# A change to a kernel

A Trainium2 kernel in Tile for eight cores. Each change is traced through the code before it is run; then its result is given, and at the end why.

## The inputs

From the reference program:

~~~python
D_MODEL = 1024
BATCH = 1
SEQ = 512
DEPTH = 1
CHUNK = 64
N_META = 16
META_PAD = CHUNK - N_META
Q_BLOCK = 128
FOX_HEADS = 8
FOX_HEAD_DIM = 64
FOX_WIDTH = FOX_HEADS * FOX_HEAD_DIM
GDN_HEADS = 8
GDN_HEAD_DIM = 64
GDN_WIDTH = GDN_HEADS * GDN_HEAD_DIM
GDN_CONV = 4
D_FF = 2816
FFN_CONV = 3
IN_SPLITS = (3 * FOX_WIDTH, FOX_HEADS, 3 * GDN_WIDTH, GDN_WIDTH, GDN_HEADS, GDN_HEADS, 2 * D_MODEL)
IN_WIDTH = 3 * FOX_WIDTH + FOX_HEADS + 4 * GDN_WIDTH + 2 * GDN_HEADS + 2 * D_MODEL
RMS_EPS = 1e-6
NEG_INF = -1e30
kernel_name = "hybrid_fox_gdn_convffn_meta"
_first_inputs = setup_float32
_narrow_inputs = setup_float32
~~~

The reference program's inputs, by name, type and shape, before any split over the cores:

~~~text
x: bfloat16 [1, 512, 1024]
meta_tokens: bfloat16 [16, 1024]
w_in: bfloat16 [1, 1024, 5656]
fgt_bias: bfloat16 [1, 8]
gdn_conv_w: bfloat16 [1, 4, 1536]
gdn_a_log: bfloat16 [1, 8]
gdn_dt_bias: bfloat16 [1, 8]
gdn_norm_w: bfloat16 [1, 64]
gate_bias: bfloat16 [1, 2048]
w_branch_fox: bfloat16 [1, 512, 1024]
w_branch_gdn: bfloat16 [1, 512, 1024]
w_out: bfloat16 [1, 1024, 1024]
norm_mix_w: bfloat16 [1, 1024]
norm_ffn_w: bfloat16 [1, 1024]
ffn_w_up: bfloat16 [1, 1024, 5632]
ffn_conv_w: bfloat16 [1, 3, 5632]
ffn_conv_b: bfloat16 [1, 5632]
ffn_w_down: bfloat16 [1, 2816, 1024]
norm_final_w: bfloat16 [1024]
~~~

## The kernel

This version passes the check below. Parts that the changes do not touch are left out, as marked.

~~~python
import numpy as np
import ml_dtypes
from concourse import mybir
import concourse.bass as bass
BF = mybir.dt.bfloat16
F = mybir.dt.float32
AF = mybir.ActivationFunctionType
OP = mybir.AluOpType
GROUPS = [list(range(8))]
EPS = 1e-6
NEG = -1e30
P = 106
NB = 5
T = P * NB
HALF = [(0, 3), (3, 2)]
KA = 6
LEVELS = (2, 4, 8, 16, 32, 64)
def input_shard_spec():
    return {}
def _consts():
    i = np.arange(128)
    p, f = i[:, None], i[None, :]
# ... lines 23 to 39 left out
def kernel(tc, ins, outs, dbg=None):
    nc = tc.nc
    out = outs[0]
    V, S, G, PE, SP = nc.vector, nc.scalar, nc.gpsimd, nc.tensor, nc.sync
# ... lines 44 to 48 left out
    with tc.sbuf_pool(name="sb", bufs=1) as sb, tc.sbuf_pool(name="wk", bufs=2) as wk, \
            tc.psum_pool(name="pp", bufs=6) as pp, tc.psum_pool(name="pq", bufs=1) as pq:
        def ps(shape, dt=F, name="ps"):
            return pp.tile(shape, dt, tag="ps", name=name)
        def mm(o, l, r, start=True, stop=True):
            PE.matmul(o, l, r, start=start, stop=stop, skip_group_check=True)
        x = ins["x"][0]
        meta = ins["meta_tokens"]
        w_in = ins["w_in"][0]
        identb_t = sb.tile([128, 128], BF, name="identb")
        cb = sb.tile([128, cb_np.shape[1]], BF, name="cb")
        cfb = sb.tile([128, 384], BF, name="cfb")
        identf_t = sb.tile([128, 128], F, name="identf")
        cf = sb.tile([128, 384], F, name="cf")
        S.dma_start(out=identb_t[:], in_=ci_d[:, :])
        junkA = sb.tile([128, 1024], BF, name="junkA")
        wz = sb.tile([128, 128], BF, name="wz")
        V.memset(wz[:], 0.0)
        xt = [sb.tile([P, 1024], BF, name=f"xt{b}") for b in range(NB)]
# ... lines 68 to 73 left out
        prowm = sb.tile([8, 128], BF, name="prowm")
        S.dma_start(out=prowm[:], in_=ins["norm_mix_w"][0].rearrange("(k p) -> k p", p=128))
        prow = sb.tile([32, 192], BF, name="prow")
        V.memset(prow[:], 0.0)
        def wload(name, cols):
            n = sum(c[1] for c in cols)
            t = sb.tile([128, 8, n], BF, name=name)
            o = 0
            for off, c in cols:
                SP.dma_start(out=t[:, :, o:o + c], in_=w_in[:, bass.ds(off, c)].rearrange("(k p) c -> p k c", p=128))
                o += c
            return t
        w_gqk = wload("w_gqk", [(pid * 64 + 1544, 64), (pid * 64 + 1544 + 512, 64)])
        w_nat = wload("w_nat", [(pid + 3592, 1), (pid + 3600, 1), (pid + 1536, 1), (pid * 64 + 3080, 64), (pid * 64 + 1024, 64)])
        hs = sb.tile([128, 4], BF, name="hs")
# ... lines 89 to 97 left out
        nw = sb.tile([128, 64], BF, name="nw")
        SP.dma_start(out=nw[:], in_=ins["gdn_norm_w"][0:1, :].partition_broadcast(128))
        xown = sb.tile([66, 1024], BF, name="xown")
        for hf in range(2):
# ... lines 102 to 105 left out
        w_gate = [[sb.tile([128, 4, 1024], BF, name=f"w_gate{i}{kh}", tag=f"big{2 * i + kh}") for kh in range(2)] for i in range(2)]
# ... lines 107 to 109 left out
        w_br = []
        for nm in ("w_branch_fox", "w_branch_gdn"):
            t = sb.tile([128, 4, 1024], BF, name=nm)
            SP.dma_start(out=t[:], in_=ins[nm][0].rearrange("(p e) c -> p e c", e=4))
            w_br.append(t)
        w_o = [sb.tile([128, 4, 1024], BF, name=f"w_o{kh}") for kh in range(2)]
        for k in range(0, 8, 2):
            SP.dma_start(out=w_o[k // 4][:, k % 4:k % 4 + 2], in_=ins["w_out"][0][k * 128:(k + 2) * 128].rearrange("(k p) c -> p k c", p=128))
        w_up = [sb.tile([128, 8, 352], BF, name=f"w_up{g}") for g in range(2)]
# ... lines 119 to 121 left out
        KR = [128, 128, 96]
        prow2 = sb.tile([24, 128], BF, name="prow2")
# ... lines 124 to 130 left out
        w_dn = sb.tile([128, 3, 1024], BF, name="w_dn")
        SP.dma_start(out=w_dn[:, 0:2], in_=ins["ffn_w_down"][0][bass.ds(pid * 352, 256), :].rearrange("(k p) c -> p k c", p=128))
        SP.dma_start(out=w_dn[0:96, 2], in_=ins["ffn_w_down"][0][bass.ds(pid * 352 + 256, 96), :])
        wfb = sb.tile([128, 256], BF, name="wfb")
# ... lines 135 to 137 left out
        identb = identb_t[:]
# ... lines 139 to 142 left out
        esel = cb[0:64, 1152:1600]
# ... lines 144 to 148 left out
        onesf = sb.tile([128, 128], F, name="onesf")
        V.memset(onesf[:], 1.0)
        onesb = sb.tile([128, 1], BF, name="onesb")
        V.memset(onesb[:], 1.0)
        nhalf = sb.tile([128, 8], F, name="nhalf")
        V.memset(nhalf[:], -0.5)
        phalf = sb.tile([128, 8], F, name="phalf")
        V.memset(phalf[:], 0.5)
        cst = sb.tile([128, 4], F, name="cst")
        V.memset(cst[:, 1:2], 1.0)
        junkV = sb.tile([128, 1024], BF, name="junkV")
        hTa = [sb.tile([128, KA, n * P], BF, name=f"hTa{h}") for h, (b0, n) in enumerate(HALF)]
        hTb = [sb.tile([128, 8 - KA, n * P], BF, name=f"hTb{h}") for h, (b0, n) in enumerate(HALF)]
        def hTk(h, k):
            return hTa[h][:, k] if k < KA else hTb[h][:, k - KA]
        ss = [sb.tile([P, n], F, name=f"ss{h}") for h, (b0, n) in enumerate(HALF)]
        rstd = [sb.tile([P, n], F, name=f"rstd{h}") for h, (b0, n) in enumerate(HALF)]
        rbc = [sb.tile([128, n * P], F, name=f"rbc{h}") for h, (b0, n) in enumerate(HALF)]
        mixw_t = sb.tile([128, 8], F, name="mixw")
        mixw = mixw_t[:]
        def mixload():
            ptm = ps([128, 8], BF, "ptm")
            PE.transpose(ptm[:], prowm[:], identb[0:8, 0:8])
            V.tensor_copy(mixw_t[:], ptm[:])
        def blk(h, j):
            b = HALF[h][0] + j
            p = ps([128, KA, P], BF, "xT")
            p2 = ps([128, 8 - KA, P], BF, "xT2")
            for k in range(8):
                PE.transpose(p[:, k] if k < KA else p2[:, k - KA], xt[b][:, k * 128:(k + 1) * 128], identb[0:P, 0:P])
            V.tensor_tensor(hTa[h][:, :, j * P:(j + 1) * P], p[:, 0:KA], mixw[:, 0:KA].unsqueeze(2).to_broadcast([128, KA, P]), OP.mult)
            for k in range(KA, 8):
                S.activation(hTb[h][:, k - KA, j * P:(j + 1) * P], p2[:, k - KA], AF.Copy, scale=mixw[:, k:k + 1])
        def sqs(h, j):
            b = HALF[h][0] + j
            acc = ss[h][:, j:j + 1]
            if b % 2 == 0:
                S.activation(junkA[0:P, :], xt[b][:], AF.Square, accum_out=acc)
            else:
                V.tensor_tensor_reduce(junkV[0:P, :], xt[b][:], xt[b][:], 1.0, 0.0, OP.mult, OP.add, acc)
        def stat(h):
            n = HALF[h][1]
            V.tensor_scalar(ss[h][:], ss[h][:], 1.0 / 1024, EPS, OP.mult, OP.add)
            G.tensor_tensor(rstd[h][:], ss[h][:], nhalf[0:P, 0:n], OP.pow)
        def rbcs(h):
            n = HALF[h][1]
            pr = ps([128, n * P], F, "pr")
            for j in range(n):
                mm(pr[:, j * P:(j + 1) * P], rstd[h][:, j:j + 1].to_broadcast([P, 128]), identf[0:P, 0:P])
            S.copy(rbc[h][:], pr[:])
        def proj(w, h, M, lo=0):
            n = HALF[h][1] * P
            p = ps([128, n], F, "proj")
            for k in range(8):
                mm(p[lo:lo + M], w[:, k, :], hTk(h, k), start=k == 0, stop=k == 7)
            return p
        uqk = [sb.tile([128, 3 + n * P], BF, name=f"uqk{h}") for h, (b0, n) in enumerate(HALF)]
        uvq = [sb.tile([128, 3 + n * P], BF, name=f"uvq{h}") for h, (b0, n) in enumerate(HALF)]
        V.memset(uqk[0][:, 0:3], 0.0)
        V.memset(uvq[0][:, 0:3], 0.0)
        def evac(u, h, p):
            n = HALF[h][1] * P
            V.tensor_tensor(u[h][:, 3:3 + n], p[:], rbc[h][:], OP.mult)
            if h == 0:
                V.tensor_copy(u[1][:, 0:3], u[0][:, 3 * P:3 * P + 3])
        nall = sb.tile([P, NB, 131], F, name="nall")
        znat = nall[:, :, 3:67]
        vnat = sb.tile([P, NB, 64], BF, name="vnat")
        fba = nall
        def nat(h):
            b0, n = HALF[h]
            for j in range(n):
                b = b0 + j
                p = ps([P, 131], F, "nat")
                for k in range(8):
                    mm(p[:], hTk(h, k)[:, j * P:(j + 1) * P], w_nat[:, k, :], start=k == 0, stop=k == 7)
                V.tensor_scalar(nall[:, b], p[:], rstd[h][:, j:j + 1], None, OP.mult)
        hsf = sb.tile([128, 4], F, name="hsf")
        y = sb.tile([P, NB, 2], F, name="y")
        e1 = sb.tile([P, NB, 2], F, name="e1")
        A_ = sb.tile([128, 1], F, name="A_")
        beta = sb.tile([P, NB], F, name="beta")
        sp = sb.tile([P, NB, 2], F, name="sp")
        g = sb.tile([P, NB], F, name="g")
        spf = sb.tile([P, NB], F, name="spf")
        def soft():
            V.tensor_scalar(y[:, :, 0], fba[:, :, 2], hsf[0:P, 0:1], -1.0, OP.add, OP.mult)
            V.tensor_scalar(y[:, :, 1], fba[:, :, 1], hsf[0:P, 2:3], None, OP.add)
            S.activation(e1[:], y[:], AF.Abs)
            S.activation(e1[:], e1[:], AF.Exp, scale=-1.0)
            S.activation(A_[:], hsf[:, 3:4], AF.Exp)
            S.activation(beta[:], fba[:, :, 0], AF.Tanh, scale=0.5)
            S.activation(e1[:], e1[:], AF.Ln, bias=cst[0:P, 1:2])
        def soft1():
            V.scalar_tensor_tensor(sp[:], y[:], 0.0, e1[:], OP.max, OP.add)
            V.tensor_scalar(g[:], sp[:, :, 1], A_[0:P], -1.0, OP.mult, OP.mult)
            for h, (b0, n) in enumerate(HALF):
                V.tensor_tensor(gl_[h][:], stril[0:P, 0:P].unsqueeze(1).to_broadcast([P, n, P]),
                                g[:, b0:b0 + n].unsqueeze(2).to_broadcast([P, n, P]), OP.mult)
            G.tensor_scalar(beta[:], beta[:], 0.5, 0.5, OP.mult, OP.add)
            G.tensor_copy(spf[:], sp[:, :, 0])
        pgs = []
        def decay_mm():
            pg = ps([P, 2, NB], F, "pg")
            mm(pg[:, 0], triu[0:P, 0:P], g[:])
            mm(pg[:, 1], onesf[0:P, 0:P], g[:])
            pgs.append(pg)
        ge = sb.tile([P, 3, NB], F, name="ge")
        e = sb.tile([P, 3, NB], F, name="e")
        def decay():
            pg = pgs[0]
            V.tensor_copy(ge[:, 0], pg[:, 0])
            V.tensor_copy(ge[:, 2], pg[:, 1])
            V.tensor_tensor(ge[:, 1], ge[:, 2], ge[:, 0], OP.subtract)
            S.activation(e[:], ge[:], AF.Exp)
        DT = [sb.tile([P, n, P], F, name=f"DT{h}") for h, (b0, n) in enumerate(HALF)]
        gl_ = [sb.tile([P, n, P], F, name=f"gl{h}") for h, (b0, n) in enumerate(HALF)]
        def dts(h):
            b0, n = HALF[h]
            W = ps([P, n, P], F, "W")
            mm(W[:], identb[0:P, 0:P], maskT[0:P, 0:P].unsqueeze(1).to_broadcast([P, n, P]), True, False)
            for i in range(n):
                mm(W[:, i], gl_[h][:, i], triu[0:P, 0:P], False, i == n - 1)
            return lambda: S.activation(DT[h][:], W[:], AF.Exp)
        par = sb.tile([128, 8], F, name="par")
        cdq = [sb.tile([128, 128], BF, name=f"cdq{j}") for j in range(4)]
        cdv = [sb.tile([64, 64], BF, name=f"cdv{j}") for j in range(4)]
        def cwts():
            pt = ps([128, 2, 4], BF, "pt")
            PE.transpose(pt[:, 0], prow[0:4, 0:128], identb[0:4, 0:4])
            PE.transpose(pt[0:64, 1], prow[0:4, 128:192], identb[0:4, 0:4])
            V.tensor_copy(par[:, 0:4], pt[:, 0])
            V.tensor_copy(par[0:64, 4:8], pt[0:64, 1])
            for j in range(4):
                V.tensor_scalar(cdq[j][:], identb, par[:, j:j + 1], None, OP.mult)
            for j in range(4):
                S.activation(cdv[j][:], identb[0:64, 0:64], AF.Copy, scale=par[0:64, 4 + j:5 + j])
        kvT = [sb.tile([128, n * P], BF, name=f"kvT{h}") for h, (b0, n) in enumerate(HALF)]
        qT = [sb.tile([64, n * P], BF, name=f"qT{h}") for h, (b0, n) in enumerate(HALF)]
        sqk = [sb.tile([64, n * P], BF, name=f"sqk{h}") for h, (b0, n) in enumerate(HALF)]
        sqq = [sb.tile([64, n * P], BF, name=f"sqq{h}") for h, (b0, n) in enumerate(HALF)]
        def conv(h, kv):
            n = HALF[h][1] * P
            if kv:
# ... lines 293 to 297 left out
                d, M = kvT[h], 128
            else:
                p = ps([64, n], F, "convq")
                for j in range(4):
                    mm(p[:], cdq[j][:, 0:64], uqk[h][:, j:j + n], j == 0, j == 3)
                d, M = qT[h], 64
            th = wk.tile([128, 3 * P], F, name="th")
            def fin_():
                S.activation(th[0:M, 0:n], p[:], AF.Tanh, scale=0.5)
                V.scalar_tensor_tensor(d[:], th[0:M, 0:n], 1.0, p[:], OP.add, OP.mult)
                if kv:
                    V.tensor_tensor(sqk[h][:], d[0:64], d[0:64], OP.mult)
                else:
                    S.activation(sqq[h][:], d[0:64], AF.Square)
            return fin_
        zs = sb.tile([P, NB, 64], F, name="zs")
        nwf = sb.tile([128, 64], F, name="nwf")
        dd = [dict(), dict()]
        def gdn(h):
            b0, n = HALF[h]
            r = dd[h]
            def t_(shape, dt, name):
                return sb.tile(shape, dt, name=f"{name}_{h}")
            def ck(t, i):
                return t[:, i * P:(i + 1) * P]
            def bcm(m):
                return m[0:P, 0:P].unsqueeze(1).to_broadcast([P, n, P])
            css = ps([P, 2, 4], F, "css")
            for i in range(n):
                mm(css[:, 0, i:i + 1], ck(sqk[h], i), onesb[0:64, :])
            KK = ps([P, n, P], F, "KK")
# ... lines 329 to 332 left out
            kn = t_([P, n], F, "kn")
            V.tensor_scalar(kn[:], css[:, 0, 0:n], 4e-6, None, OP.add)
            V.reciprocal(c[:], kn[:])
            V.tensor_tensor(c[:], c[:], beta[:, b0:b0 + n], OP.mult)
            yield
            NT = t_([P, n, P], BF, "NT")
# ... lines 339 to 341 left out
            for i in range(n):
                PE.transpose(pn[:, i], ck(kvT[h], i), identb)
            U = wk.tile([P, n, P], BF, name=f"U{h}")
            V.tensor_tensor(U[:], NT[:], bcm(m1T), OP.mult)
            V.tensor_tensor(U[:], U[:], bcm(identb), OP.add)
            NmT = []
            for li in range(6):
                t = t_([P, n, P], BF, f"NmT{li}")
                (V if li < 2 else G).tensor_tensor(t[:], NT[:], bcm(mT[li]), OP.mult)
                NmT.append(t)
            G.tensor_tensor(kn[:], kn[:], phalf[0:P, 0:n], OP.pow)
            yield
            pT0 = ps([P, n, P], BF, "pT0")
            for i in range(n):
                PE.transpose(pT0[:, i], U[:, i], identb[0:P, 0:P])
            Tt = wk.tile([P, n, P], BF, name=f"T{h}")
            S.copy(Tt[:], pT0[:])
            yield
            kvn = t_([P, n, 128], BF, "kvn")
            S.copy(kvn[:], pn[:])
            for li in range(6):
                pX = ps([P, n, P], F, "pX")
                for i in range(n):
                    mm(pX[:, i], NmT[li][:, i], Tt[:, i])
                X = wk.tile([P, n, P], BF, name=f"X{h}")
                if h == 0:
                    V.tensor_copy(X[:], pX[:])
                else:
                    S.copy(X[:], pX[:])
                yield
                last = li == 5
# ... lines 373 to 375 left out
                if not last:
                    pT = ps([P, n, P], F, "pT")
                    mm(pT[:], identb[0:P, 0:P], Tt[:], True, False)
                    for i in range(n):
                        mm(pT[:, i], U[:, i], X[:, i], False, i == n - 1)
                    Tt = wk.tile([P, n, P], BF, name=f"T{h}")
                    S.copy(Tt[:], pT[:])
                Un = wk.tile([P, n, P], BF, name=f"U{h}")
                V.tensor_tensor(Un[:], pU[:], U[:], OP.add)
                U = Un
                if li == 0:
                    rhs = t_([P, n, 128], BF, "rhs")
                    kt = t_([P, n, 64], BF, "kt")
                    ce = t_([P, 3, n], F, "ce")
                    V.tensor_scalar(ce[:, 0], kn[:], 0.5, None, OP.mult)
                    V.tensor_scalar(ce[:, 1], e[:, 0, b0:b0 + n], -1.0, None, OP.mult)
                    V.tensor_tensor(ce[:, 2], c[:], e[:, 1, b0:b0 + n], OP.mult)
                    def bce(i):
                        return ce[:, i].unsqueeze(2).to_broadcast([P, n, 64])
                    G.tensor_tensor(rhs[:, :, 0:64], kvn[:, :, 64:128], bce(0), OP.mult)
                    G.tensor_tensor(rhs[:, :, 64:128], kvn[:, :, 0:64], bce(1), OP.mult)
                    G.tensor_tensor(kt[:], kvn[:, :, 0:64], bce(2), OP.mult)
                if li == 3:
                    KQ = ps([P, n, P], F, "KQ")
                    for i in range(n):
                        mm(KQ[:, i], ck(kvT[h], i)[0:64], ck(qT[h], i))
                    AT = t_([P, n, P], BF, "AT")
                    for i in range(n):
                        V.scalar_tensor_tensor(AT[:, i], KQ[:, i], c[:, i:i + 1], DT[h][:, i], OP.mult, OP.mult)
                if li == 4:
# ... lines 406 to 408 left out
                    qe = t_([P, n], F, "qe")
                    V.tensor_scalar(qe[:], css[:, 0:n], 64e-6, 64 * 4e-12, OP.mult, OP.add)
                if last:
                    r["U"] = U
# ... lines 413 to 417 left out
            if h == 0:
                V.tensor_copy(vk[:], pv[:])
            else:
                S.copy(vk[:], pv[:])
            yield
            pM = ps([64, n, 64], F, "pM")
            for i in range(n):
                mm(pM[:, i], vk[:, i, 64:128], kt[:, i], True, False)
                mm(pM[:, i], cdI[:, b0 + i], identb[0:64, 0:64], False, True)
            pB = ps([64, n, 64], F, "pB")
            for i in range(n):
                mm(pB[:, i], kt[:, i], vk[:, i, 0:64])
            MT = t_([64, n, 64], BF, "MT")
            S.copy(MT[:], pM[:])
            Bs = t_([64, n, 64], F, "Bs")
            V.tensor_copy(Bs[:], pB[:])
            r.update(AT=AT, qe=qe, Bs=Bs, MT=MT, vk=vk)
            yield
        qd = [sb.tile([64, n, P], F, name=f"qd{h}", tag=f"gl{h}") for h, (b0, n) in enumerate(HALF)]
        cdI = sb.tile([64, NB, 64], BF, name="cdI")
        def qdec(h):
            b0, n = HALF[h]
            p = ps([64, n, P], F, "Vp")
            for i in range(n):
                mm(p[:, i], g[:, b0 + i:b0 + i + 1].to_broadcast([P, 64]), triu[0:P, 0:P])
            S.activation(qd[h][:], p[:], AF.Exp)
            V.tensor_tensor(qd[h][:], qd[h][:], qT[h][:].rearrange("p (n t) -> p n t", n=n), OP.mult)
        def qmat(h):
            b0, n = HALF[h]
            r = dd[h]
            pQ = ps([64, n, P], F, "pQ")
            for i in range(n):
                mm(pQ[:, i], r["vk"][:, i, 64:128], r["AT"][:, i])
            QM = sb.tile([64, n, P], BF, name=f"QM_{h}")
            V.tensor_tensor(QM[:], pQ[:], qd[h][:], OP.add)
            r["QM"] = QM
        onf = sb.tile([P, NB, 64], BF, name="onf")
        fk = sb.tile([128, T], BF, name="fk")
        nc8 = sb.tile([P, T], F, name="nc8")
        def slots(dst, src):
            pot = ps([64, T], BF, "pot")
            for b in range(NB):
                PE.transpose(pot[:, b * P:(b + 1) * P], src[:, b], identb[0:P, 0:P])
            V.tensor_copy(dst[:, :, 0:64].rearrange("p s (h t) -> p h s t", h=2), pot[:, 16:528].rearrange("p (h s t) -> p h s t", h=2, s=8))
            V.tensor_copy(dst[:, :, 64:66], pot[:, 14:16].unsqueeze(1).to_broadcast([64, 8, 2]))
        def a2a(dst, src):
            with tc.collective(replica_groups=GROUPS, shared_outs=[dst[:]], sems=1) as cc:
                inc = cc.remote_dma_broadcast_einops(dst[:], src[:], remote_sem=cc.sems[0], rearrange="R (d e) S f -> S (R d) e f", sizes={"e": 4})
                cc.wait_inc(cc.sems[0], inc, acquire=[dst[:]])
        osl = [sb.tile([64, 8, 66], BF, name=f"osl{i}") for i in range(2)]
        orc = [sb.tile([128, 4, 66], BF, name=f"orc{i}") for i in range(2)]
        pre = sb.tile([P, NB], F, name="pre")
        def fkp(h):
            b0, n = HALF[h]
            p = proj(w_fk, h, 64, 64)
            V.tensor_tensor(fk[64:128, b0 * P:(b0 + n) * P], p[64:128], rbc[h][64:128], OP.mult)
        def prefix():
            G.memset(pre[:, 0:1], 0.0)
            for b in range(4):
                G.tensor_tensor(pre[:, b + 1:b + 2], pre[:, b:b + 1], spf[:, b:b + 1], OP.add)
        def csum(h):
            b0, n = HALF[h]
            pc = ps([P, n, P], F, "pc")
            for i in range(n):
                mm(pc[:, i], spf[:, b0 + i:b0 + i + 1].to_broadcast([P, P]), triu[0:P, 0:P], True, False)
                mm(pc[:, i], pre[:, b0 + i:b0 + i + 1].to_broadcast([P, P]), onesf[0:P, 0:P], False, True)
            S.activation(nc8[:, b0 * P:(b0 + n) * P], pc[:].rearrange("p n t -> p (n t)"), AF.Copy, scale=8.0)
        def foxb(b):
            h = 0 if b < 3 else 1
            j = b - HALF[h][0]
            nk = (b + 1) * P
            lq = uvq[h][64:128, 3 + j * P:3 + (j + 1) * P]
            pieces = [(0, nk)] if nk <= 512 else [(0, 4 * P), (4 * P, P)]
            s2 = wk.tile([P, T], F, name="s2")
            mx = wk.tile([P, 2], F, name="mx")
            for pi, (k0, w) in enumerate(pieces):
                sp_ = pq.tile([128, 512], F, name="S_", tag="S_") if pi == 0 else ps([128, 512], F, "S_2")
                dg = k0 + w == nk
                mm(sp_[0:P, 0:w], lq, fk[64:128, k0:k0 + w], True, not dg)
                if dg:
                    mm(sp_[0:P, w - P:w], identb[0:P, 0:P], foxm[0:P, 0:P], False, True)
                V.tensor_tensor_reduce(s2[:, k0:k0 + w], sp_[0:P, 0:w], nc8[:, k0:k0 + w], 0.125, -3e38, OP.add, OP.max, mx[:, pi:pi + 1])
            if len(pieces) > 1:
                V.tensor_tensor(mx[:, 0:1], mx[:, 0:1], mx[:, 1:2], OP.max)
            V.tensor_scalar(mx[:, 0:1], mx[:, 0:1], -1.0, None, OP.mult)
            yield
            pb = wk.tile([P, T], BF, name="pb")
            lsum = wk.tile([P, 1], F, name="lsum")
            S.activation(pb[:, 0:nk], s2[:, 0:nk], AF.Exp, bias=mx[:, 0:1], accum_out=lsum[:])
            yield
            V.reciprocal(lsum[:], lsum[:])
            pP = ps([P, NB, P], BF, "pP")
            for jj in range(b + 1):
                PE.transpose(pP[:, jj], pb[:, jj * P:(jj + 1) * P], identb[0:P, 0:P])
            PT = wk.tile([P, NB, P], BF, name="PT")
            S.copy(PT[:, 0:b + 1], pP[:, 0:b + 1])
            yield
            pO = ps([P, 64], F, "pO")
            for jj in range(b + 1):
                mm(pO[:], PT[:, jj], vnat[:, jj], jj == 0, jj == b)
            S.activation(onf[:, b], pO[:], AF.Copy, scale=lsum[:])
            yield
        def foxy():
            for q in range(2):
                py = ps([128, 4, 66], F, "pyf")
                for k in range(4):
                    for ee in range(4):
                        mm(py[:, k], w_br[0][:, ee, (q * 4 + k) * 128:(q * 4 + k + 1) * 128], orc[0][:, ee], ee == 0, ee == 3)
                V.scalar_tensor_tensor(mf[q][:], gth[0][:, q * 4:q * 4 + 4], 1.0, py[:], OP.add, OP.mult)
                yield
        mf = [sb.tile([128, 4, 66], F, name=f"mf{q}") for q in range(2)]
        gth = [sb.tile([128, 8, 66], F, name=f"gth{gi}") for gi in range(2)]
        parl = sb.tile([128, 32], F, name="parl")
        ffnw = parl[:, 8:16]
        gb = sb.tile([128, 16], F, name="gb")
        hTo = sb.tile([128, 8, 66], BF, name="hTo")
        def gates_pre():
            so_ = sb.tile([66, 1], F, name="sown")
            S.activation(junkA[0:66, :], xown[:], AF.Square, accum_out=so_[:])
            V.tensor_scalar(so_[:], so_[:], 1.0 / 1024, EPS, OP.mult, OP.add)
            G.tensor_tensor(so_[:], so_[:], nhalf[0:66, 0:1], OP.pow)
            V.tensor_scalar(nwf[:], nw[:], 0.5, None, OP.mult)
            zt = sb.tile([P, NB, 64], F, name="zt", tag="junkV")
            S.activation(zt[:], znat, AF.Tanh, scale=0.5)
            V.scalar_tensor_tensor(zs[:], zt[:], 1.0, znat, OP.add, OP.mult)
            G.tensor_tensor(zs[:], zs[:], nwf[0:P].unsqueeze(1).to_broadcast([P, NB, 64]), OP.mult)
            yield
            ptl = ps([128, 32], BF, "ptl")
            PE.transpose(ptl[:], prow[:, 0:128], identb[0:32, 0:32])
            V.tensor_copy(parl[:], ptl[:])
            xnf = sb.tile([66, 1024], F, name="xnf")
            V.tensor_scalar(xnf[:], xown[:], so_[:], None, OP.mult)
            V.tensor_scalar(gb[:], parl[:, 16:32], 0.5, None, OP.mult)
            yield
            for q in range(2):
                p = ps([128, 4, 66], F, "xoT")
                for k in range(4):
                    PE.transpose(p[:, k], xnf[:, (q * 4 + k) * 128:(q * 4 + k + 1) * 128], identf[0:66, 0:66])
                V.tensor_tensor(hTo[:, q * 4:q * 4 + 4], p[:], mixw[:, q * 4:q * 4 + 4].unsqueeze(2).to_broadcast([128, 4, 66]), OP.mult)
                yield
        def gates():
            for q in range(4):
# ... lines 560 to 566 left out
                for k4 in range(4):
                    cc_ = q * 4 + k4
                    S.activation(gth[cc_ // 8][:, cc_ % 8], p[:, k4], AF.Tanh, scale=0.5, bias=gb[:, cc_:cc_ + 1])
                yield
        def chain(*gs):
            for g_ in gs:
                yield from g_
        ga = gdn(0)
        gb_ = gdn(1)
        gt = gates()
        fy = foxy()
        gp = gates_pre()
        l1 = chain(foxb(0), foxb(2), foxb(4))
        l2 = chain(foxb(1), foxb(3))
        done = set()
        def step(s):
            if id(s) in done:
                return
            try:
                next(s)
            except StopIteration:
                done.add(id(s))
        ET = mybir.EngineType
        with tc.manual_schedule(engines={ET.PE, ET.Activation, ET.DVE, ET.Pool}):
            pw_ = pq.tile([128, 512], F, name="pw_", tag="pw_")
            def warm(c):
                for i in range(c):
                    mm(pw_[:].rearrange("p (a b) -> p a b", a=4), wz[:], wz[:].unsqueeze(1).to_broadcast([128, 4, 128]), True, True)
            warm(7)
            mixload()
            blk(0, 0)
            sqs(0, 0)
            sqs(0, 1)
            blk(0, 1)
            warm(1)
            blk(0, 2)
            sqs(0, 2)
            warm(1)
            blk(1, 0)
            blk(1, 1)
# ... lines 607 to 625 left out
            evac(uvq, 1, pa1)
            f0 = conv(0, True)
            f1 = conv(1, True)
            soft1()
            prefix()
# ... lines 631 to 633 left out
            f1()
            warm(1)
            step(ga)
            step(gb_)
            d0()
            f2 = conv(0, False)
            step(ga)
            d1()
            step(gb_)
            f2()
            f3 = conv(1, False)
            decay_mm()
            f3()
# ... lines 647 to 652 left out
            step(gp)
            rnd = 0
            for b in range(NB):
                G.tensor_scalar(cdI[:, b], identb[0:64, 0:64], e[0:64, 2, b:b + 1], None, OP.mult)
            sent = []
            def fox_send():
                if id(l1) in done and id(l2) in done and not sent:
                    sent.append(1)
                    slots(osl[0], onf)
                    a2a(orc[0], osl[0])
            while "U" not in dd[0] or "U" not in dd[1]:
                step(ga)
                step(gb_)
                if rnd == 0:
                    csum(0)
                    csum(1)
                step(gp)
                if rnd >= 2:
                    step(l1)
# ... lines 672 to 680 left out
            S0 = sb.tile([64, NB, 64], BF, name="Sst")
            og = sb.tile([P, NB, 64], BF, name="og")
            V.tensor_copy(S0[:, 1], dd[0]["Bs"][:, 0])
            def scan(i):
                r = dd[0 if i < 3 else 1]
                ii = i if i < 3 else i - 3
                pS = ps([64, 64], F, "pS")
                mm(pS[:], r["MT"][:, ii], S0[:, i])
                V.tensor_tensor(S0[:, i + 1], pS[:], r["Bs"][:, ii], OP.add)
            def outp(h):
                b0, n = HALF[h]
                r = dd[h]
                po = ps([P, n, 64], F, "po")
                for i in range(n):
                    b = b0 + i
                    mm(po[:, i], r["AT"][:, i], r["vk"][:, i, 0:64], True, b == 0)
                    if b:
                        mm(po[:, i], r["QM"][:, i], S0[:, b], False, True)
                yield
                o2 = sb.tile([P, n, 64], F, name=f"o2{h}", tag=f"DT{h}")
                S.activation(o2[:], po[:], AF.Square)
                o_ = sb.tile([P, n, 64], F, name=f"o_{h}", tag=f"rbc{h}")
                V.tensor_tensor(o_[:], po[:], zs[:, b0:b0 + n], OP.mult)
                so = sb.tile([P, n], F, name=f"so{h}")
                V.reduce_sum(so[:], o2[:], axis=mybir.AxisListType.X)
                V.scalar_tensor_tensor(so[:], so[:], 1.0 / 64, r["qe"][:], OP.mult, OP.add)
                G.tensor_tensor(so[:], so[:], nhalf[0:P, 0:n], OP.pow)
                yield
                V.tensor_tensor(og[:, b0:b0 + n], o_[:], so[:].unsqueeze(2).to_broadcast([P, n, 64]), OP.mult)
                yield
            oA, oB = outp(0), outp(1)
# ... lines 712 to 727 left out
                step(l1)
                step(l2)
            fox_send()
            step(oA)
            for _ in range(60):
                step(gt)
            step(oB)
            slots(osl[1], og)
            warm(4)
        a2a(orc[1], osl[1])
        with tc.manual_schedule(engines={ET.PE, ET.Activation, ET.DVE, ET.Pool}):
            for _ in range(3):
                step(fy)
            warm(2)
        h2f = [sb.tile([128, 8, 258], BF, name=f"h2f{hf}", tag=f"big{hf}") for hf in range(2)]
        rec = [sb.tile([128, 8, 256], BF, name=f"rec{hf}", tag=f"big{2 + hf}") for hf in range(2)]
        mr = [sb.tile([128, 4, 66], BF, name=f"mr{q}") for q in range(2)]
        for q in range(2):
            py = ps([128, 4, 66], F, "pyg")
            for k in range(4):
                for ee in range(4):
                    mm(py[:, k], w_br[1][:, ee, (q * 4 + k) * 128:(q * 4 + k + 1) * 128], orc[1][:, ee], ee == 0, ee == 3)
            mg = sb.tile([128, 4, 66], F, name=f"mg{q}")
            V.scalar_tensor_tensor(mg[:], gth[1][:, q * 4:q * 4 + 4], 1.0, py[:], OP.add, OP.mult)
            V.tensor_tensor(mr[q][:], mg[:], mf[q][:], OP.add)
        ev = [sb.tile([128, 8, 256], BF, name="ev0", tag="w_branch_fox")] + [sb.tile([64, 8, 256], BF, name=f"ev{1 + i}", tag=("w_branch_gdn", "hTa0")[i]) for i in range(2)]
        with tc.collective(replica_groups=GROUPS, shared_outs=[t[:] for t in h2f + rec + ev], sems=7) as cc, \
                tc.manual_schedule(engines={ET.PE, ET.Activation, ET.DVE, ET.Pool}):
            h1 = sb.tile([66, 1024], F, name="h1", tag="xnf")
            h1h = sb.tile([66, 1024], BF, name="h1h", tag="xt0")
            h1l = sb.tile([64, 1024], BF, name="h1l", tag="xt1")
            s1 = sb.tile([66, 2], F, name="s1")
            pws = []
            for c in range(2):
                p = ps([66, 512], F, "pw")
                for k in range(8):
                    mm(p[:], mr[k // 4][:, k % 4], w_o[k // 4][:, k % 4, c * 512:(c + 1) * 512], k == 0, k == 7)
                cs = slice(c * 512, (c + 1) * 512)
                V.scalar_tensor_tensor(h1[:, cs], p[:], 0.5, xown[:, cs], OP.mult, OP.add)
                S.activation(junkA[0:66, 0:512], h1[:, cs], AF.Square, scale=1.0 / 32, accum_out=s1[:, c:c + 1])
                (S.copy if c == 0 else V.tensor_copy)(h1h[:, cs], h1[:, cs])
            warm(2)
            ph = ps([128, 8, 66], BF, "ph")
            for k in range(8):
                PE.transpose(ph[:, k], h1h[:, k * 128:(k + 1) * 128], identb[0:66, 0:66])
            warm(3)
            r1 = sb.tile([66, 1], F, name="r1")
            V.scalar_tensor_tensor(r1[:], s1[:, 0:1], EPS, s1[:, 1:2], OP.add, OP.add)
            r2 = sb.tile([66, 1], F, name="r2")
            G.tensor_tensor(r2[:], r1[:], nhalf[0:66, 0:1], OP.pow)
            hw_ = sb.tile([128, 8, 66], F, name="hw_", tag="junkV")
            V.tensor_tensor(hw_[:], ph[:], ffnw.unsqueeze(2).to_broadcast([128, 8, 66]), OP.mult)
            prr = ps([128, 66], F, "prr")
            mm(prr[:], r2[:].to_broadcast([66, 128]), identf[0:66, 0:66])
            h2s = [sb.tile([128, 8, 34 - 2 * hf], BF, name=f"h2s{hf}") for hf in range(2)]
            V.tensor_tensor(h2s[0][:, :, 0:32], hw_[:, :, 0:32], prr[:, 0:32].unsqueeze(1).to_broadcast([128, 8, 32]), OP.mult)
            V.tensor_tensor(h2s[0][:, :, 32:34], hw_[:, :, 64:66], prr[:, 64:66].unsqueeze(1).to_broadcast([128, 8, 2]), OP.mult)
            V.tensor_tensor(h2s[1][:], hw_[:, :, 32:64], prr[:, 32:64].unsqueeze(1).to_broadcast([128, 8, 32]), OP.mult)
            V.tensor_copy(h2f[0][:, :, 0:2], h2s[0][:, :, 32:34])
            for hf in range(2):
                inc = cc.remote_dma_broadcast_einops(h2f[hf][:, :, 2:258], h2s[hf][:, :, 0:32], remote_sem=cc.sems[hf], repeat="R p k f -> S p k (R f)")
                cc.wait_inc(cc.sems[hf], inc, acquire=[h2f[hf][:]])
            V.tensor_tensor(h1l[:], h1[0:64], h1h[0:64], OP.subtract)
            pt2 = ps([128, 32], BF, "pt2")
            PE.transpose(pt2[:, 0:24], prow2[:], identb[0:24, 0:24])
            par2 = sb.tile([128, 24], F, name="par2")
            S.copy(par2[:], pt2[:, 0:24])
            tot = pq.tile([128, 2, 256], F, name="tot", tag="S_")
            mm(tot[:].rearrange("p a (b c) -> p (a b) c", b=2), wz[:], wz[:].unsqueeze(1).to_broadcast([128, 4, 128]), True, False)
            for src in (h1h, h1l):
                warm(2)
                for hf in range(2):
                    lo = hf * 224 + 96
                    for q in range(4):
                        mm(tot[:, hf], esel[:, lo - 32 * q:lo + 128 - 32 * q], src[0:64, q * 256:(q + 1) * 256], False, False)
            V.tensor_copy(h2f[1][:, :, 0:2], h2f[0][:, :, 256:258])
            actT = [[sb.tile([128, 256], BF, name=f"actT{k}{hf}") for hf in range(2)] for k in range(3)]
            def up(k, hf):
                R_ = KR[k]
                cv = []
                for gi in range(2):
                    p = ps([R_, 258], F, "pu")
                    for kk in range(8):
                        mm(p[:], w_up[gi][:, kk, k * 128:k * 128 + R_], h2f[hf][:, kk], kk == 0, kk == 7)
                    pc0 = gi * 12 + k * 4
                    a0 = wk.tile([128, 256], F, name=f"a0{gi}", tag=("s2", "a01")[gi])
                    S.activation(a0[0:R_], p[:, 2:258], AF.Identity, scale=par2[0:R_, pc0 + 2:pc0 + 3], bias=par2[0:R_, pc0 + 3:pc0 + 4])
                    V.scalar_tensor_tensor(a0[0:R_], p[:, 1:257], par2[0:R_, pc0 + 1:pc0 + 2], a0[0:R_], OP.mult, OP.add)
                    V.scalar_tensor_tensor(a0[0:R_], p[:, 0:256], par2[0:R_, pc0:pc0 + 1], a0[0:R_], OP.mult, OP.add)
                    cv.append(a0)
                th = wk.tile([128, 256], F, name="thf", tag="th")
                S.activation(th[0:R_], cv[0][0:R_], AF.Tanh, scale=0.5)
                V.scalar_tensor_tensor(th[0:R_], th[0:R_], 1.0, cv[0][0:R_], OP.add, OP.mult)
                o4 = actT[k][hf][0:R_].rearrange("p (b r i) -> p r b i", b=2, r=8)
                G.tensor_tensor(o4, th[0:R_].rearrange("p (r b i) -> p r b i", b=2, r=8), cv[1][0:R_].rearrange("p (r b i) -> p r b i", b=2, r=8), OP.mult)
            part = [[sb.tile([128, 2, 2, 256], BF, name=f"part{hf}{ch}", tag=("w_o0", "xt2", "w_o1", "xt3")[2 * hf + ch]) for ch in range(2)] for hf in range(2)]
            def send(hf, ch):
                inc = cc.remote_dma_broadcast_einops(rec[hf][ch * 64:(ch + 1) * 64], part[hf][ch][:].rearrange("p q b c -> p (q b) c"), remote_sem=cc.sems[2 + hf], rearrange="R (S i) j c -> S (j i) R c", sizes={"i": 16})
                if ch == 1:
                    cc.wait_inc(cc.sems[2 + hf], 2 * inc, acquire=[rec[hf][:]])
            def down(hf, mid=None):
                pd = {}
                for ks in ((0, 1), (2,)):
                    for ch in range(2):
                        for b in range(2):
# ... lines 833 to 837 left out
                            if 2 in ks:
                                dst = part[hf][ch][:, :, b]
                                src = p[:].rearrange("p (q c) -> p q c", q=2)
                                if b == 0 or hf == 0:
                                    S.activation(dst, src, AF.Copy, scale=0.5)
                                else:
                                    V.tensor_scalar(dst, src, 0.5, None, OP.mult)
                        if 2 in ks:
                            send(hf, ch)
                    if mid is not None:
                        mid()
                        mid = None
            sf = [sb.tile([128, 1], F, name=f"sf{hf}") for hf in range(2)]
            def total(hf):
                for r in range(8):
                    mm(tot[:, hf], identb, rec[hf][:, r], False, r == 7)
                S.activation(junkA[:, 0:256], tot[:, hf], AF.Square, scale=1.0 / 32, accum_out=sf[hf][:])
            def pows(hf):
                pf2 = ps([128, 1], F, "pf2")
                mm(pf2[:], quadm, sf[hf][:])
                rf = sb.tile([128, 1], F, name=f"rf{hf}")
                V.tensor_scalar(rf[:], pf2[:], EPS, None, OP.add)
                rf2 = sb.tile([128, 1], F, name=f"rf2{hf}")
                G.tensor_tensor(rf2[:], rf[:], nhalf[:, 0:1], OP.pow)
                return rf2
            def final(hf, rf2):
                fin = sb.tile([128, 256], BF, name=f"fin{hf}")
                V.scalar_tensor_tensor(fin[:], tot[:, hf], rf2[:], wfb[:], OP.mult, OP.mult)
                for i in range(1 + hf):
                    n = 128 // (1 + hf)
                    e_ = ev[hf + i]
                    inc = cc.remote_dma_broadcast_einops(e_[:], fin[i * n:(i + 1) * n], remote_sem=cc.sems[4 + hf + i], repeat="R p f -> S p R f")
                    cc.wait_inc(cc.sems[4 + hf + i], inc, acquire=[e_[:]])
                    for q in range(n // 32):
                        o = out[0].rearrange("(h r t) (q c) -> h q t r c", h=2, t=32, q=4)[hf, q + 2 * i]
                        (SP, S)[hf * (q % 2)].dma_start(out=o, in_=e_[q * 32:(q + 1) * 32])
# ... lines 874 to 882 left out
            final(0, rfs[0])
            warm(8)
            total(1)
            final(1, pows(1))
        if dbg is not None:
            dbg(locals())
~~~

## The check

Each version is built for the chip and then run in the instruction-level simulator with its race detector on. The run must end, and the outputs must be finite and agree with the reference within bounds. A version can fail by a data race, a semaphore race, a deadlock, NaN or inf, wrong values, a read of memory that it has not written, or a refusal by the build. The simulator fills memory that was never written with NaN and refuses most reads of bytes that still belong to an earlier tile. Tile gives a tile its slot at its first write; tiles of one tag take their slots in the order in which the code first writes them, while other ready work may be reordered; a deadlock over slots is found when the kernel is built.

## Change 1, to the kernel above

~~~diff
--- before.py
+++ after.py
@@ -460,10 +460,9 @@
                 PE.transpose(pot[:, b * P:(b + 1) * P], src[:, b], identb[0:P, 0:P])
             V.tensor_copy(dst[:, :, 0:64].rearrange("p s (h t) -> p h s t", h=2), pot[:, 16:528].rearrange("p (h s t) -> p h s t", h=2, s=8))
             V.tensor_copy(dst[:, :, 64:66], pot[:, 14:16].unsqueeze(1).to_broadcast([64, 8, 2]))
-        def a2a(dst, src):
-            with tc.collective(replica_groups=GROUPS, shared_outs=[dst[:]], sems=1) as cc:
-                inc = cc.remote_dma_broadcast_einops(dst[:], src[:], remote_sem=cc.sems[0], rearrange="R (d e) S f -> S (R d) e f", sizes={"e": 4})
-                cc.wait_inc(cc.sems[0], inc, acquire=[dst[:]])
+        def a2a(i):
+            inc = ca.remote_dma_broadcast_einops(orc[i][:], osl[i][:], remote_sem=ca.sems[i], rearrange="R (d e) S f -> S (R d) e f", sizes={"e": 4})
+            ca.wait_inc(ca.sems[i], inc, acquire=[orc[i][:]])
         osl = [sb.tile([64, 8, 66], BF, name=f"osl{i}") for i in range(2)]
         orc = [sb.tile([128, 4, 66], BF, name=f"orc{i}") for i in range(2)]
         pre = sb.tile([P, NB], F, name="pre")
@@ -525,12 +524,13 @@
                         mm(py[:, k], w_br[0][:, ee, (q * 4 + k) * 128:(q * 4 + k + 1) * 128], orc[0][:, ee], ee == 0, ee == 3)
                 V.scalar_tensor_tensor(mf[q][:], gth[0][:, q * 4:q * 4 + 4], 1.0, py[:], OP.add, OP.mult)
                 yield
-        mf = [sb.tile([128, 4, 66], F, name=f"mf{q}") for q in range(2)]
+        mf = [sb.tile([128, 4, 66], BF, name=f"mf{q}") for q in range(2)]
         gth = [sb.tile([128, 8, 66], F, name=f"gth{gi}") for gi in range(2)]
         parl = sb.tile([128, 32], F, name="parl")
         ffnw = parl[:, 8:16]
         gb = sb.tile([128, 16], F, name="gb")
         hTo = sb.tile([128, 8, 66], BF, name="hTo")
+        xT = sb.tile([128, 8, 66], BF, name="xT")
         def gates_pre():
             so_ = sb.tile([66, 1], F, name="sown")
             S.activation(junkA[0:66, :], xown[:], AF.Square, accum_out=so_[:])
@@ -542,6 +542,10 @@
             V.scalar_tensor_tensor(zs[:], zt[:], 1.0, znat, OP.add, OP.mult)
             G.tensor_tensor(zs[:], zs[:], nwf[0:P].unsqueeze(1).to_broadcast([P, NB, 64]), OP.mult)
             yield
+            pxT = ps([128, 8, 66], BF, "pxT")
+            for k in range(8):
+                PE.transpose(pxT[:, k], xown[:, k * 128:(k + 1) * 128], identb[0:66, 0:66])
+            S.copy(xT[:], pxT[:])
             ptl = ps([128, 32], BF, "ptl")
             PE.transpose(ptl[:], prow[:, 0:128], identb[0:32, 0:32])
             V.tensor_copy(parl[:], ptl[:])
@@ -587,7 +591,8 @@
             except StopIteration:
                 done.add(id(s))
         ET = mybir.EngineType
-        with tc.manual_schedule(engines={ET.PE, ET.Activation, ET.DVE, ET.Pool}):
+        with tc.collective(replica_groups=GROUPS, shared_outs=[orc[0][:], orc[1][:]], sems=2) as ca, \
+                tc.manual_schedule(engines={ET.PE, ET.Activation, ET.DVE, ET.Pool}):
             pw_ = pq.tile([128, 512], F, name="pw_", tag="pw_")
             def warm(c):
                 for i in range(c):
@@ -659,7 +664,7 @@
                 if id(l1) in done and id(l2) in done and not sent:
                     sent.append(1)
                     slots(osl[0], onf)
-                    a2a(orc[0], osl[0])
+                    a2a(0)
             while "U" not in dd[0] or "U" not in dd[1]:
                 step(ga)
                 step(gb_)
@@ -734,49 +739,54 @@
             step(oB)
             slots(osl[1], og)
             warm(4)
-        a2a(orc[1], osl[1])
-        with tc.manual_schedule(engines={ET.PE, ET.Activation, ET.DVE, ET.Pool}):
-            for _ in range(3):
-                step(fy)
-            warm(2)
+            a2a(1)
         h2f = [sb.tile([128, 8, 258], BF, name=f"h2f{hf}", tag=f"big{hf}") for hf in range(2)]
         rec = [sb.tile([128, 8, 256], BF, name=f"rec{hf}", tag=f"big{2 + hf}") for hf in range(2)]
-        mr = [sb.tile([128, 4, 66], BF, name=f"mr{q}") for q in range(2)]
-        for q in range(2):
-            py = ps([128, 4, 66], F, "pyg")
-            for k in range(4):
-                for ee in range(4):
-                    mm(py[:, k], w_br[1][:, ee, (q * 4 + k) * 128:(q * 4 + k + 1) * 128], orc[1][:, ee], ee == 0, ee == 3)
-            mg = sb.tile([128, 4, 66], F, name=f"mg{q}")
-            V.scalar_tensor_tensor(mg[:], gth[1][:, q * 4:q * 4 + 4], 1.0, py[:], OP.add, OP.mult)
-            V.tensor_tensor(mr[q][:], mg[:], mf[q][:], OP.add)
         ev = [sb.tile([128, 8, 256], BF, name="ev0", tag="w_branch_fox")] + [sb.tile([64, 8, 256], BF, name=f"ev{1 + i}", tag=("w_branch_gdn", "hTa0")[i]) for i in range(2)]
         with tc.collective(replica_groups=GROUPS, shared_outs=[t[:] for t in h2f + rec + ev], sems=7) as cc, \
                 tc.manual_schedule(engines={ET.PE, ET.Activation, ET.DVE, ET.Pool}):
-            h1 = sb.tile([66, 1024], F, name="h1", tag="xnf")
-            h1h = sb.tile([66, 1024], BF, name="h1h", tag="xt0")
-            h1l = sb.tile([64, 1024], BF, name="h1l", tag="xt1")
-            s1 = sb.tile([66, 2], F, name="s1")
-            pws = []
-            for c in range(2):
-                p = ps([66, 512], F, "pw")
-                for k in range(8):
-                    mm(p[:], mr[k // 4][:, k % 4], w_o[k // 4][:, k % 4, c * 512:(c + 1) * 512], k == 0, k == 7)
-                cs = slice(c * 512, (c + 1) * 512)
-                V.scalar_tensor_tensor(h1[:, cs], p[:], 0.5, xown[:, cs], OP.mult, OP.add)
-                S.activation(junkA[0:66, 0:512], h1[:, cs], AF.Square, scale=1.0 / 32, accum_out=s1[:, c:c + 1])
-                (S.copy if c == 0 else V.tensor_copy)(h1h[:, cs], h1[:, cs])
-            warm(2)
-            ph = ps([128, 8, 66], BF, "ph")
-            for k in range(8):
-                PE.transpose(ph[:, k], h1h[:, k * 128:(k + 1) * 128], identb[0:66, 0:66])
-            warm(3)
+            h1 = sb.tile([128, 8, 66], F, name="h1", tag="xnf")
+            h1h = sb.tile([128, 8, 66], BF, name="h1h", tag="xt0")
+            h1l = sb.tile([128, 8, 66], BF, name="h1l", tag="xt1")
+            pws = [ps([128, 4, 66], F, f"pw{q}") for q in range(2)]
+            for q in range(2):
+                mm(pws[q][:], wz[:], wz[:, 0:66].unsqueeze(1).to_broadcast([128, 4, 66]), True, False)
+            def wout(src, kq, q, stop=False):
+                for j in range(4):
+                    for k in range(4):
+                        mm(pws[q][:, j], w_o[kq][:, k, (q * 4 + j) * 128:(q * 4 + j + 1) * 128], src[kq][:, k], False, stop and j == 3 and k == 3)
+            for _ in range(3):
+                step(fy)
+            for kq in range(2):
+                for q in range(2):
+                    wout(mf, kq, q)
+            mg = [sb.tile([128, 4, 66], BF, name=f"mg{q}") for q in range(2)]
+            for q in range(2):
+                py = ps([128, 4, 66], F, "pyg")
+                for k in range(4):
+                    for ee in range(4):
+                        mm(py[:, k], w_br[1][:, ee, (q * 4 + k) * 128:(q * 4 + k + 1) * 128], orc[1][:, ee], ee == 0, ee == 3)
+                V.scalar_tensor_tensor(mg[q][:], gth[1][:, q * 4:q * 4 + 4], 1.0, py[:], OP.add, OP.mult)
+            for kq in range(2):
+                for q in range(2):
+                    wout(mg, kq, q, kq == 1)
+            sq = sb.tile([128, 8, 66], F, name="sq", tag="xt4")
+            pr1 = ps([66, 1], F, "pr1")
+            for q in range(2):
+                qs_ = slice(q * 4, q * 4 + 4)
+                V.scalar_tensor_tensor(h1[:, qs_], pws[q][:], 0.5, xT[:, qs_], OP.mult, OP.add)
+                S.activation(sq[:, qs_], h1[:, qs_], AF.Square, scale=1.0 / 32)
+                warm(1)
+                for k in range(q * 4, q * 4 + 4):
+                    mm(pr1[:], sq[:, k], onesf[:, 0:1], k == 0, k == 7)
             r1 = sb.tile([66, 1], F, name="r1")
-            V.scalar_tensor_tensor(r1[:], s1[:, 0:1], EPS, s1[:, 1:2], OP.add, OP.add)
+            V.tensor_scalar(r1[:], pr1[:], EPS, None, OP.add)
             r2 = sb.tile([66, 1], F, name="r2")
             G.tensor_tensor(r2[:], r1[:], nhalf[0:66, 0:1], OP.pow)
             hw_ = sb.tile([128, 8, 66], F, name="hw_", tag="junkV")
-            V.tensor_tensor(hw_[:], ph[:], ffnw.unsqueeze(2).to_broadcast([128, 8, 66]), OP.mult)
+            V.tensor_tensor(hw_[:], h1[:], ffnw.unsqueeze(2).to_broadcast([128, 8, 66]), OP.mult)
+            S.copy(h1h[:], h1[:])
+            warm(2)
             prr = ps([128, 66], F, "prr")
             mm(prr[:], r2[:].to_broadcast([66, 128]), identf[0:66, 0:66])
             h2s = [sb.tile([128, 8, 34 - 2 * hf], BF, name=f"h2s{hf}") for hf in range(2)]
@@ -787,7 +797,7 @@
             for hf in range(2):
                 inc = cc.remote_dma_broadcast_einops(h2f[hf][:, :, 2:258], h2s[hf][:, :, 0:32], remote_sem=cc.sems[hf], repeat="R p k f -> S p k (R f)")
                 cc.wait_inc(cc.sems[hf], inc, acquire=[h2f[hf][:]])
-            V.tensor_tensor(h1l[:], h1[0:64], h1h[0:64], OP.subtract)
+            V.tensor_tensor(h1l[:], h1[:], h1h[:], OP.subtract)
             pt2 = ps([128, 32], BF, "pt2")
             PE.transpose(pt2[:, 0:24], prow2[:], identb[0:24, 0:24])
             par2 = sb.tile([128, 24], F, name="par2")
@@ -797,9 +807,9 @@
             for src in (h1h, h1l):
                 warm(2)
                 for hf in range(2):
-                    lo = hf * 224 + 96
-                    for q in range(4):
-                        mm(tot[:, hf], esel[:, lo - 32 * q:lo + 128 - 32 * q], src[0:64, q * 256:(q + 1) * 256], False, False)
+                    for k in range(8):
+                        q, j = k // 2, k % 2
+                        mm(tot[q * 32:q * 32 + 32, hf, j * 128:(j + 1) * 128], src[:, k, hf * 32:hf * 32 + 32], identb, False, False)
             V.tensor_copy(h2f[1][:, :, 0:2], h2f[0][:, :, 256:258])
             actT = [[sb.tile([128, 256], BF, name=f"actT{k}{hf}") for hf in range(2)] for k in range(3)]
             def up(k, hf):
~~~

### Trace

1. Hunks in order.
 - `a2a(i)` now uses a shared handle `ca`, `ca.sems[i]`, `osl[i]`, `orc[i]`.
 - `mf` becomes BF. New SBUF tile `xT` [128,8,66] BF.
 - `gates_pre` gains eight transposes of `xown` into PSUM `pxT`, copied by ScalarE to `xT`.
 - The first manual schedule is wrapped in a collective with `orc[0]`, `orc[1]`, two semaphores.
 - `a2a(0)` stays in `fox_send`; `a2a(1)` moves to the end of the first schedule.
 - The `fy` steps and the `pyg` matmuls move inside the `cc` collective. `mr` goes, and `mg` becomes BF.
 - `h1`, `h1h`, `h1l` become channel-major. `pws`, `sq` (tag `xt4`) and `pr1` are new; `s1` and `ph` go.
 - `hw_` reads `h1`; `h1l` covers [128,8,66].
 - `tot` receives 32-partition matmuls instead of the `esel` ones.

2. Semaphores of `ca`. Could the two exchanges meet on one count? `remote_sem=ca.sems[i]` and `ca.wait_inc(ca.sems[i], inc, ...)` give i=0 and i=1 separate semaphores. Each gets one send and one wait of `inc`. A peer that runs ahead raises sems[1] only. `osl[0]` and `osl[1]` are separate, written once each by `slots` before their send.

3. Peer writes into `orc`. Could a peer write into it while it holds other data? `orc0` and `orc1` share no tag, and no local instruction but the broadcasts of `a2a` writes them. Announcing them at the start is harmless. The readers, `foxy` and `pyg`, come after `a2a(0)` and `a2a(1)` in code, and each wait acquires its own tile. `ca` is bound before either call. The order is closed by the acquire.

4. `pxT`. Size is 8·66·2 = 1056 B, one bank. Chunk k starts at byte 132k, a multiple of 4, with 66 (even) elements, so the 2-byte transpose's word pairing in the Trainium skill's PSUM page lands each pair in its own word. `xown` has 66 rows, filled by its loads (lines partly left out, but already read by the `Square` above). For slots: `pxT` is dead after `S.copy`, before `ptl` is written, so the peak of `ps` tiles in the `gates_pre` step stays at one extra, as `ptl` alone gave.

5. Program-order liveness in the `cc` part. `pws[0]`, `pws[1]` hold two of six `ps` slots. `pyf` or `pyg` adds at most two (q=0 and q=1), giving four. Later `pr1` and `prr` join after the `py` tiles are read. Six suffices; no seventh live tile appears. `tot` takes tag `S_`, whose last `foxb` user has finished.

6. `pws` accumulation. The opener `mm(pws[q][:], wz[:], ...[128,4,66], True, False)` covers 264 fp32 columns, 1056 B, on 128 partitions. It clears that bank's bits, writes zeros and sets the bits. All `wout` matmuls use start False and add. q=0, j=0, k=0 adds `w_o[0][:,0,0:128]` against `mf[0][:,0]`; a middle trip, kq=1, q=0, j=2, k=1, takes W rows 640–767, columns 256–383; the last, kq=1, q=1, j=3, k=3, takes rows 896–1023, columns 896–1023. `w_o[kq][:,k]` holds rows kq·512+k·128, and `src[kq][:,k]` holds the same channels. The sum is W^T(mf+mg), transposed from the old output. The stop flag falls on j=3 only; last_mm has no effect by the PSUM page.

7. Is `mf` ready? `foxy` yields twice; three `step(fy)` calls run both q and finish. Both `mf` tiles are written before `wout(mf, ...)`. Rounding the two branches to BF separately adds error of the size of the old BF `mr` rounding, so it stays small.

8. `h1` and its statistic. `0.5*pws + xT` has one PSUM and one SBUF input; both are channel-major with the same 66 tokens. `Square` with scale 1/32 gives h²/1024. `pr1[66,1]` sums `sq[:,k]` against ones: k=0 start, k=4 adds, k=7 stop. `warm(1)` writes `pw_`, another bank, so the bits of `pr1` survive. `r1` adds EPS once, as before. VectorE may read `pws[1]` while TensorE writes `pr1`, in a different tile and therefore bank.

9. Reused tags. `sq` needs 2112 B where `xt4` had 2048 B, so the slot grows slightly, while `mf`, `mr` and `mg` shrink by about 3 KB; with `xT` at 1056 B the net falls. `h1` (2112) fits `xnf` (4096). `h1h`, `h1l` (1056 each) fit `xt0`, `xt1`. The earlier owners were last read in the projection stage or `gates_pre`.

10. `tot`. The opener writes zeros on all 128 partitions, 512 columns, with start. For k=0: q=0, j=0, partitions 0–31, columns 0–127. For k=5: q=2, j=1, partitions 64–95, columns 128–255. For k=7: q=3, partitions 96–127, columns 128–255. The source slice is [128,32] by `identb` [128,128], giving 32 tokens × 128 channels. Channel k·128 equals q·256+j·128, and token hf·32+t sits on partition 32q+t, the layout of `final`. Is start partition 96 legal? The TensorE page lists output starts 0/32/64/96 for column tiles. All have K=128, so no row tiles differ; column tiles use disjoint quadrants.

11. The move past the `cc` entry. `ev[0]` has tag `w_branch_fox`, `ev[1]` `w_branch_gdn`, and `foxy` and `pyg` now read `w_br` after `shared_outs` names those tiles. Could peers overwrite the weights? A slot passes to `ev` only once `w_br` is released, and a release depends on all accessors, the late reads included. So the announcement of readiness is held until `pyg` finishes. Could that cycle? `pyf` and `pyg` run on PE and need `orc` (from `ca`), `gth` and `w_br`; none needs `cc` or a later Pool result. If the announcement sits on Pool, the next Pool work is the `r2` pow, which the `pyg` matmuls do not need. Peers' `h2s` sends wait for every core's announcement, which rests only on `ca` traffic. No cycle shows, unless the entry itself stalls PE or VectorE, which no printed line shows.

12. `hw_` and `h1l`. `hw_` multiplies fp32 `h1` by `ffnw` per channel, which is closer to the reference than the old BF value. `h1h` is written whole by `S.copy` before `h1l` and `tot` read it; both `h1l` inputs start at partition 0. The `prr` broadcast is unchanged.

13. Weighing. Layouts, accumulation bits, slots and semaphores close. The riskiest access is `w_br` read after `cc` opens with `ev` on the same tags; it is closed by the release waiting on every accessor. The remaining doubt is how the entry is placed in the queues, with a deadlock as the fault if it blocks PE. The forecast is a pass.

Verdict before the run: it passes the check (chance of passing: 73 in 100).

### Result

The version passed the check.

## Why change 1 passed

A near version deadlocked:

~~~text
concourse.bass_interp.DeadlockException: Deadlock detected!
Tile sq_1595 (needed by I-1598, InstActivation from kernel.py::778) is waiting for a slot of tag 'junkA' of pool 'sb' (bufs=1); all of that tag's slots are held by junkA_114.
If the tiles on a line above must be live at the same time, raise bufs= for their tag or give some of them another tag.
Core 0, ins I-1600, InstMatmult from kernel.py::54 deadlocked waiting for instruction I-1598, InstActivation from kernel.py::778 to complete in instruction I-1600
Core 0, ins I-1601, InstMatmult from kernel.py::54 deadlocked waiting for instruction I-1598, InstActivation from kernel.py::778 to complete in instruction I-1601
[cut]
~~~

From that version to this one:

~~~diff
--- before.py
+++ after.py
@@ -771,5 +771,5 @@
                 for q in range(2):
                     wout(mg, kq, q, kq == 1)
-            sq = sb.tile([128, 8, 66], F, name="sq", tag="junkA")
+            sq = sb.tile([128, 8, 66], F, name="sq", tag="xt4")
             pr1 = ps([66, 1], F, "pr1")
             for q in range(2):
~~~

The place most easily broken is the new scratch tile, `sq = sb.tile([128, 8, 66], F, name="sq", tag="xt4")`, in a pool with bufs=1. A tag's slot passes on only after every access to its present tile, later ones included.

`xt[4]` is finished by then: `blk(1, 1)` reads it (3+1=4) in the projection stage, as would `sqs(1, 1)`, whose call is among the left-out lines. No printed line reads or writes it later, so `sq` can take the slot.

The near version differs only in `tag="junkA"`. Its message says `sq_1595` waits for tag 'junkA', held by `junkA_114`. That tile is still needed after `sq`: `total` writes `S.activation(junkA[:, 0:256], tot[:, hf], AF.Square, ...)`. That write reads `tot` after `rec` is added, and `rec` depends on the FFN, on `h2s`, on `prr`, on `r2` and on `pr1`, which sums `sq`. So the slot's release waits for the tile that waits for the slot.

The blocked `I-1598` is likely the `Square` into `sq`; `I-1600` and `I-1601` are likely `pr1` matmuls. The rule comes from the message and from Tile's release of a tile after all its accessors.

On a chip. No chip run of this version is shown, and a pass in the simulator leaves that open.

The trace in hindsight. The forecast was right. Step 9 decided it, by noting that the tags' earlier owners were last read earlier; it speaks of reads alone, whereas the near version broke on a later write to the tag's old tile.

Step 4 is false in "`pxT` is dead after `S.copy`, before `ptl` is written": `S.copy` is on ScalarE and the `ptl` transpose on TensorE, and no line orders them, so both may hold a slot, two of six.

Step 11 rested on a guess about where the announcement is queued. The pass settles, for the simulator, the doubt about `w_br` under the `ev` tags and the start partition 96. Step 9's last reads rest partly on left-out lines.

To carry over. When a new tile borrows a tag in a bufs=1 pool, find every later use of the tile that holds the slot, and check that none of them depends on the new tile or is held behind its first write by the engine order of a manual schedule.
